# A change to a kernel

A Trainium2 kernel in Tile. Each change is traced through the code before it is run; then its result is given, and at the end why.

## The inputs

From the reference program:

~~~python
D_MODEL = 1024
BATCH = 1
SEQ = 256
DEPTH = 1
PLE_DIM = 256
ATTN_HEADS = 8
HEAD_DIM = 64
ATTN_WIDTH = ATTN_HEADS * HEAD_DIM
MOBA_BLOCK = 256
MOBA_TOPK = 3
Q_CHUNK = 128
REL_BUCKETS = 32
REL_MAX_DIST = 128
SSM_WIDTH = 512
SSM_GROUP = 16
SSM_GROUPS = SSM_WIDTH // SSM_GROUP
SSM_STATE = 64
DT_MIN = 1e-3
DT_MAX = 1e-1
IN_SIZES = (ATTN_WIDTH, ATTN_WIDTH, ATTN_WIDTH, ATTN_WIDTH,
            SSM_WIDTH, SSM_WIDTH,
            D_MODEL, D_MODEL)
IN_WIDTH = sum(IN_SIZES)
IN_SPLITS = tuple(int(s) for s in np.cumsum(IN_SIZES)[:-1])
DEEPNORM_ALPHA = (2.0 * DEPTH) ** 0.25
DEEPNORM_BETA = (8.0 * DEPTH) ** -0.25
LN_EPS = 1e-5
kernel_name = "moba_s5_gated_hybrid_deepnorm"
_drawn_inputs = setup_inputs
def setup_inputs(seed: int = 0) -> dict:
    key = jax.random.key(seed)
    ks = jax.random.split(key, 20)
    f32 = jnp.float32
    def nrm(k, shape, scale):
        return scale * jax.random.normal(k, shape, f32)
    n = jnp.arange(SSM_STATE, dtype=f32)
    return {
        'x': nrm(ks[0], (BATCH, SEQ, D_MODEL), 1.0),
        'p': nrm(ks[1], (DEPTH, BATCH, SEQ, PLE_DIM), 1.0),
        'w_in': nrm(ks[2], (DEPTH, D_MODEL, IN_WIDTH), D_MODEL ** -0.5),
        'w_attn_proj': nrm(ks[3], (DEPTH, ATTN_WIDTH, D_MODEL), ATTN_WIDTH ** -0.5),
        'w_ssm_proj': nrm(ks[4], (DEPTH, SSM_WIDTH, D_MODEL), SSM_WIDTH ** -0.5),
        'w_out': nrm(ks[5], (DEPTH, D_MODEL, D_MODEL), DEEPNORM_BETA * D_MODEL ** -0.5),
        'ssm_a_re': -0.5 * jnp.exp(nrm(ks[6], (DEPTH, SSM_GROUPS, SSM_STATE), 0.05)),
        'ssm_a_im': math.pi * n + nrm(ks[7], (DEPTH, SSM_GROUPS, SSM_STATE), 0.01),
        'ssm_log_dt': jax.random.uniform(ks[8], (DEPTH, SSM_GROUPS), f32,
                                         math.log(DT_MIN), math.log(DT_MAX)),
        'ssm_b_re': nrm(ks[9], (DEPTH, SSM_GROUPS, SSM_STATE, SSM_GROUP), (2 * SSM_GROUP) ** -0.5),
        'ssm_b_im': nrm(ks[10], (DEPTH, SSM_GROUPS, SSM_STATE, SSM_GROUP), (2 * SSM_GROUP) ** -0.5),
        'ssm_c_re': nrm(ks[11], (DEPTH, SSM_GROUPS, SSM_GROUP, SSM_STATE), SSM_STATE ** -0.5),
        'ssm_c_im': nrm(ks[12], (DEPTH, SSM_GROUPS, SSM_GROUP, SSM_STATE), SSM_STATE ** -0.5),
        'ssm_d': nrm(ks[13], (DEPTH, SSM_WIDTH), 1.0),
        'w_glu': nrm(ks[14], (DEPTH, SSM_WIDTH, 2 * SSM_WIDTH), SSM_WIDTH ** -0.5),
        'w_ple_gate': nrm(ks[15], (DEPTH, D_MODEL, D_MODEL), D_MODEL ** -0.5),
        'w_ple_proj': nrm(ks[16], (DEPTH, PLE_DIM, D_MODEL), PLE_DIM ** -0.5),
        'ln_g': 1.0 + nrm(ks[17], (DEPTH, D_MODEL), 0.02),
        'ln_b': nrm(ks[18], (DEPTH, D_MODEL), 0.02),
        'rel_bias': nrm(ks[19], (REL_BUCKETS, ATTN_HEADS), 0.5),
    }
def setup_inputs(seed=0):
    import zlib
    import numpy as np
    out = dict(_drawn_inputs(seed))
    spreads = {}
    factors = {'ssm_a_re': 64.0,
     'ssm_a_im': 64.0,
     'ssm_log_dt': 64.0,
     'ssm_b_re': 64.0,
     'ssm_b_im': 64.0,
     'ssm_c_re': 64.0,
     'ssm_c_im': 64.0,
     'ln_g': 8.237,
     'ln_b': 8.331,
     'rel_bias': 4.79}
    for name, (base, spread) in spreads.items():
        noise = np.random.default_rng([zlib.crc32(name.encode()), seed]).standard_normal(out[name].shape)
        drawn = base * np.exp(spread * noise) if base else spread * noise
        out[name] = __import__('jax').numpy.asarray(drawn.astype(out[name].dtype))
    for name, factor in factors.items():
        out[name] = (out[name] * factor).astype(out[name].dtype)
    return out
~~~

## The kernel

This version passes the check below.

~~~python
import math
from contextlib import ExitStack
import numpy as np
import concourse.bass as bass
import concourse.tile as tile
from concourse import mybir
from concourse._compat import with_exitstack
F32 = mybir.dt.float32
F32R = mybir.dt.float32r
BF16 = mybir.dt.bfloat16
I32 = mybir.dt.int32
AF = mybir.ActivationFunctionType
ALU = mybir.AluOpType
AX = mybir.AxisListType
P = 128
S = 256
D = 1024
KD = D // P
H = 8
L = 4
NJ = S // L
GP = 16
NPH = 5 + NJ
ALPHA = 2.0 ** 0.25
EPS = 1e-5
NEG = -1.0e30
NWARM = 9
MAGIC = 12582912.0
LOG2E = 1.4426950408889634
LN2_HI = 0.693359375
LN2_LO = -2.12194440e-4
TP1 = 6.28125
TP2 = float((np.float32(2 * math.pi - TP1).view(np.uint32) & np.uint32(0xFFFFF000)).view(np.float32))
TP3 = 2 * math.pi - TP1 - TP2
INV2PI = 1.0 / (2 * math.pi)
TWO_PI = float(np.nextafter(np.float32(2 * math.pi), np.float32(0)))
C_ID, C_MK, C_J, C_OH = 0, P, P + 8, P + 8 + NPH
C_W = C_OH + 384
def bc(ap, axis, n):
    dims = [list(d) for d in ap.ap]
    dims.insert(axis, [0, n])
    return bass.AP(tensor=ap.tensor, offset=ap.offset, ap=dims)
@with_exitstack
def hybrid_layer_kernel(ctx: ExitStack, tc, xT, x, pT, w_in, w_ap, w_sp, w_out, par, bp, cp,
                        dsk, w_glu, w_pg, w_pp, lng, lnb, relb, cst, out):
    nc = tc.nc
    V, A, G, PE = nc.vector, nc.scalar, nc.gpsimd, nc.tensor
    pool = ctx.enter_context(tc.tile_pool(name="sb", bufs=1))
    ps = ctx.enter_context(tc.tile_pool(name="ps", bufs=1, space=bass.MemoryType.PSUM))
    dr = ctx.enter_context(tc.tile_pool(name="dr", bufs=1, space=bass.MemoryType.DRAM))
    cnt = [0]
    def T(shape, tag, dt=F32, bufs=1, nm=None):
        cnt[0] += 1
        return pool.tile(list(shape), dt, name=f"{nm or tag}_{cnt[0]}", tag=tag, bufs=bufs)
    def PS(tag, bufs):
        cnt[0] += 1
        return ps.tile([P, 512], F32, name=f"{tag}_{cnt[0]}", tag=tag, bufs=bufs)
    def acc():
        return PS("acc", 4)
    def aux():
        return PS("aux", 4)
    cs = T([P, C_W], "cst")
    ident = cs[:, C_ID:C_ID + P]
    mask = cs[:, C_MK:C_MK + 8]
    jmul = cs[:, C_J:C_J + NPH]
    onehot = cs[0:33, C_OH:C_OH + 384]
    NRAW, NHI, NLO = 5, 3, 3
    units = []
    def add_units(w, k, c0, n):
        v = w.rearrange("(k p) n -> p k n", p=P)
        for k0 in range(0, k // P, 2):
            units.append(v[:, k0:k0 + 2, c0:c0 + n])
    COL = dict(q=0, k=512, v=1024, za=1536, u=2048, zs=2560, ga=3072, gs=4096)
    raw, hi, lo = {}, {}, {}
    st = dict(load=0, split=0)
    def load_next(pieces=1):
        i = st["load"]
        if i >= len(units):
            return
        st["load"] += 1
        t = T([P, 2, 512], "raw", bufs=NRAW)
        for k in range(pieces):
            w = 2 // pieces
            nc.sync.dma_start(t[:, k * w:k * w + w], units[i][:, k * w:k * w + w])
        raw[i] = t
    tail_w = {}
    def split_next(pieces=1):
        i = st["split"]
        if i >= len(units):
            return
        st["split"] += 1
        r = raw.pop(i)
        j = i - (len(units) - 4)
        if j < 0:
            h = T([P, 2, 512], "whi", F32R, NHI)
            l = T([P, 2, 512], "wlo", F32R, NLO)
        else:
            if j == 0:
                tail_w.update(h0=T([P, 2, 2, 512], "xh", F32R), h1=T([P, 2, 2, 512], "xl", F32R),
                              l0=T([P, 2, 2, 512], "tb", F32R), l1=T([P, 2, 2, 512], "sc", F32R))
            h, l = tail_w[f"h{j // 2}"][:, j % 2], tail_w[f"l{j // 2}"][:, j % 2]
        for k in range(pieces):
            w = 2 // pieces
            sl = slice(k * w, k * w + w)
            A.activation(h[:, sl], r[:, sl], AF.Copy)
            V.tensor_sub(l[:, sl], r[:, sl], h[:, sl].bitcast(F32))
        hi[i], lo[i] = h, l
    def mm(o, a, b, start, stop):
        return PE.matmul(o, a, b, start=start, stop=stop, skip_group_check=True)
    add_units(w_in, D, COL["u"], 512)
    add_units(w_in, D, COL["za"], 512)
    add_units(w_in, D, COL["zs"], 512)
    add_units(w_in, D, COL["q"], 512)
    add_units(w_in, D, COL["k"], 512)
    add_units(w_in, D, COL["v"], 512)
    for n in range(2):
        add_units(w_in, D, COL["ga"] + 512 * n, 512)
    for n in range(2):
        add_units(w_in, D, COL["gs"] + 512 * n, 512)
    for n in range(2):
        add_units(w_ap, 512, 512 * n, 512)
    for n in range(2):
        add_units(w_glu, 512, 512 * n, 512)
    for n in range(2):
        add_units(w_pg, D, 512 * n, 512)
    for n in range(2):
        add_units(w_pp, 256, 512 * n, 512)
    for n in range(2):
        add_units(w_sp, 512, 512 * n, 512)
    wo = w_out.rearrange("(k p) n -> p k n", p=P)
    for k0 in (0, 4):
        for n in range(2):
            for kk in (0, 2):
                units.append(wo[:, k0 + kk:k0 + kk + 2, 512 * n:512 * n + 512])
    ctx.enter_context(tc.manual_schedule(engines={mybir.EngineType.PE}))
    wz = T([P, 512], "B0", BF16)
    V.memset(wz, 0.0)
    wp = aux()
    for _ in range(NWARM):
        mm(wp, wz[:, 0:P], wz, True, True)
    nc.scalar.preload_act_table_set("silu_and_others")
    xh = T([P, KD, S], "xh", F32R)
    xl = T([P, KD, S], "xl", F32R)
    xs = T([P, KD, S], "sc")
    pr = T([P, 3, GP], "par")
    for c in range(4):
        t = T([P, 2, 512], "raw", bufs=NRAW)
        raw[c] = t
        for k in range(2):
            kk = 2 * c + k
            nc.sync.dma_start(t[:, k], units[c][:, k])
            nc.sync.dma_start(xs[:, kk], xT[:, kk])
            A.activation(xh[:, kk], xs[:, kk], AF.Copy)
            V.tensor_sub(xl[:, kk], xs[:, kk], xh[:, kk].bitcast(F32))
        if c < 2:
            split_next(2)
        if c == 0:
            nc.sync.dma_start(pr, par)
    st["load"] = 4
    load_next()
    nc.sync.dma_start(cs, cst)
    br = T([P, 2, GP, 16], "brw")
    nc.sync.dma_start(br, bp)
    cr = T([P, 2, GP, 16], "crw")
    nc.sync.dma_start(cr, cp)
    dk = T([P, 4], "dk")
    rb = T([33, 8], "rb")
    V.memset(rb, NEG)
    ptr = T([P, 2, S], "Ct")
    ph = T([P, 2, S], "ph", F32R)
    pl = T([P, 2, S], "pl", F32R)
    def small_loads():
        nc.sync.dma_start(dk, dsk)
        nc.sync.dma_start(rb[0:32, :], relb)
        nc.sync.dma_start(ptr, pT)
        G.tensor_scalar(ph, ptr, 1.0, None, op0=ALU.mult)
        G.tensor_sub(pl, ptr, ph.bitcast(F32))
    qT = T([P, 4, S], "qT")
    kT = T([P, 4, S], "kT")
    vN = T([P, 2, 512], "vN")
    zaT = T([P, 4, S], "zaT")
    zs = T([P, 2, 512], "zs")
    ta = {}
    def sm(nm, w=1, dt=F32):
        sh = [P, GP] if w == 1 else [P, GP, w]
        return T(sh, nm, dt)
    st5 = {}
    def expm(x, nm):
        xc = sm(nm + "xc")
        V.tensor_scalar(xc, x, -88.0, 88.0, op0=ALU.max, op1=ALU.min)
        t = sm(nm + "t")
        V.tensor_scalar(t, xc, LOG2E, MAGIC + 127.0, op0=ALU.mult, op1=ALU.add)
        kf = sm(nm + "k")
        V.tensor_scalar(kf, t, MAGIC + 127.0, None, op0=ALU.subtract)
        r = sm(nm + "r")
        V.scalar_tensor_tensor(r, kf, -LN2_HI, xc, op0=ALU.mult, op1=ALU.add)
        V.scalar_tensor_tensor(r, kf, -LN2_LO, r, op0=ALU.mult, op1=ALU.add)
        p2 = sm(nm + "p")
        V.tensor_scalar(p2.bitcast(I32), t.bitcast(I32), 23, None, op0=ALU.logical_shift_left)
        q = sm(nm + "q")
        V.tensor_scalar(q, r, 1.0 / 5040, None, op0=ALU.mult)
        for c in (1.0 / 720, 1.0 / 120, 1.0 / 24, 1.0 / 6, 0.5, 1.0):
            V.scalar_tensor_tensor(q, q, c, r, op0=ALU.add, op1=ALU.mult)
        return p2, q
    are, aim, ldt = pr[:, 0, :], pr[:, 1, :], pr[:, 2, :]
    hpi = T([P, 1], "hpi")
    V.memset(hpi, math.pi / 2)
    def s5_scalars():
        p2, q = expm(ldt, "e1")
        dt = sm("dt")
        V.scalar_tensor_tensor(dt, q, 1.0, p2, op0=ALU.add, op1=ALU.mult)
        xa = sm("xa")
        V.tensor_mul(xa, dt, are)
        ang = sm("ang")
        V.tensor_mul(ang, dt, aim)
        p2, q = expm(xa, "e2")
        em1 = sm("em1")
        V.tensor_mul(em1, p2, q)
        V.scalar_tensor_tensor(em1, p2, -1.0, em1, op0=ALU.add, op1=ALU.add)
        mg = sm("mg", 5)
        V.memset(mg[:, :, 0], 1.0)
        V.scalar_tensor_tensor(mg[:, :, 1], q, 1.0, p2, op0=ALU.add, op1=ALU.mult)
        V.tensor_mul(mg[:, :, 2], mg[:, :, 1], mg[:, :, 1])
        V.tensor_mul(mg[:, :, 3], mg[:, :, 2], mg[:, :, 1])
        V.tensor_mul(mg[:, :, 4], mg[:, :, 2], mg[:, :, 2])
        st5.update(em1=em1, mg=mg, ang=ang)
    def s5_angles():
        ang = st5["ang"]
        n = sm("an")
        V.tensor_scalar(n, ang, INV2PI, MAGIC, op0=ALU.mult, op1=ALU.add)
        V.tensor_scalar(n, n, MAGIC, None, op0=ALU.subtract)
        r = sm("ar")
        V.scalar_tensor_tensor(r, n, -TP1, ang, op0=ALU.mult, op1=ALU.add)
        V.scalar_tensor_tensor(r, n, -TP2, r, op0=ALU.mult, op1=ALU.add)
        V.scalar_tensor_tensor(r, n, -TP3, r, op0=ALU.mult, op1=ALU.add)
        fh = sm("fh")
        V.tensor_scalar(fh, r, INV2PI, 1536.0, op0=ALU.mult, op1=ALU.add)
        V.tensor_scalar(fh, fh, 1536.0, None, op0=ALU.subtract)
        fl = sm("fl")
        V.scalar_tensor_tensor(fl, fh, -TP1, r, op0=ALU.mult, op1=ALU.add)
        V.scalar_tensor_tensor(fl, fh, -TP2, fl, op0=ALU.mult, op1=ALU.add)
        V.scalar_tensor_tensor(fl, fh, -TP3, fl, op0=ALU.mult, op1=ALU.add)
        V.tensor_scalar(fl, fl, INV2PI, None, op0=ALU.mult)
        hr = sm("hr")
        V.tensor_scalar(hr, r, 0.5, None, op0=ALU.mult)
        st5.update(fh=fh, fl=fl, hr=hr)
    def s5_phases():
        fh, fl = st5["fh"], st5["fl"]
        d = sm("A0", NPH)
        l = sm("A1", NPH)
        jb = bc(jmul, 1, GP)
        G.tensor_mul(d, bc(fh, 2, NPH), jb)
        V.tensor_mul(l, bc(fl, 2, NPH), jb)
        n = sm("B0", NPH)
        V.tensor_add(n, d, l)
        V.tensor_scalar(n, n, MAGIC, MAGIC, op0=ALU.add, op1=ALU.subtract)
        V.tensor_sub(d, d, n)
        V.tensor_add(d, d, l)
        si = sm("sn", NPH)
        co = sm("co", NPH)
        ab = sm("B1", NPH)
        V.scalar_tensor_tensor(ab, d, -1.0, d, op0=ALU.mult, op1=ALU.max)
        hs = sm("hs")
        A.activation(si, d, AF.Sin, scale=TWO_PI)
        A.activation(co, ab, AF.Sin, scale=-TWO_PI, bias=hpi)
        A.activation(hs, st5["hr"], AF.Sin)
        st5.update(si=si, co=co, hs=hs)
    def s5_abar():
        si, co, hs, mg, em1 = (st5[k] for k in ("si", "co", "hs", "mg", "em1"))
        ar = sm("Ar", 5)
        ai = sm("Ai", 5)
        V.tensor_mul(ar, mg, co[:, :, 0:5])
        V.tensor_mul(ai, mg, si[:, :, 0:5])
        nr = sm("nr")
        V.scalar_tensor_tensor(nr, hs, -2.0, hs, op0=ALU.mult, op1=ALU.mult)
        V.tensor_mul(nr, nr, mg[:, :, 1])
        V.tensor_add(nr, nr, em1)
        ni = ai[:, :, 1]
        den = sm("den")
        t = sm("dent")
        V.tensor_mul(den, are, are)
        V.tensor_mul(t, aim, aim)
        V.tensor_add(den, den, t)
        V.reciprocal(den, den)
        fr = sm("fr")
        fi = sm("fi")
        V.tensor_mul(fr, nr, are)
        V.tensor_mul(t, ni, aim)
        V.tensor_add(fr, fr, t)
        V.tensor_mul(fr, fr, den)
        V.tensor_mul(fi, ni, are)
        V.tensor_mul(t, nr, aim)
        V.tensor_sub(fi, fi, t)
        V.tensor_mul(fi, fi, den)
        b = sm("bb", 32).rearrange("p g (r c) -> p r g c", r=2)
        t2 = sm("bt", 16)
        frb, fib = bc(fr, 2, 16), bc(fi, 2, 16)
        V.tensor_mul(b[:, 0], br[:, 0], frb)
        V.tensor_mul(t2, br[:, 1], fib)
        V.tensor_sub(b[:, 0], b[:, 0], t2)
        V.tensor_mul(b[:, 1], br[:, 1], frb)
        V.tensor_mul(t2, br[:, 0], fib)
        V.tensor_add(b[:, 1], b[:, 1], t2)
        bd = T([P, 2, GP, 32], "Bbd")
        G.memset(bd, 0.0)
        for g2 in range(2):
            rw = slice(64 * g2, 64 * g2 + 64)
            G.tensor_scalar(bd[rw, :, :, 16 * g2:16 * g2 + 16], b[rw], 1.0, None, op0=ALU.mult)
        st5.update(Ar=ar, Ai=ai, b=b, bd=bd)
    def s5_bt(part):
        b = st5["b"]
        o = st5[f"Bt{part}"] = T([P, 8, 2, 4, 16], f"A{part}")
        t = T([P, 2, 8, 4, 16], f"B{part}")
        for r in range(2):
            g = slice(8 * r, 8 * r + 8)
            ar = bc(st5["Ar"][:, g, 0:4], 3, 16)
            ai = bc(st5["Ai"][:, g, 0:4], 3, 16)
            b0, b1 = bc(b[:, part, g], 2, 4), bc(b[:, 1 - part, g], 2, 4)
            e = (G, V)[part]
            e.tensor_mul(o[:, :, r], b0, ar)
            e.tensor_mul(t[:, r], b1, ai)
            (e.tensor_add if part else e.tensor_sub)(o[:, :, r], o[:, :, r], t[:, r])
    def s5_btT(part):
        src = st5[f"Bt{part}"]
        dst = T([P, 8, P], f"BT{part}")
        for hf in range(2):
            p_ = aux()
            for i in range(4):
                gpp = 4 * hf + i
                PE.transpose(p_[:, i * P:(i + 1) * P],
                             src[:, gpp].rearrange("p r n c -> p (r n c)"), ident)
            A.activation(dst[:, 4 * hf:4 * hf + 4, :].rearrange("p a b -> p (a b)"), p_, AF.Copy)
        st5[f"BT{part}"] = dst
    def s5_ca(part):
        ar = bc(st5["Ar"], 3, 16)
        ai = bc(st5["Ai"], 3, 16)
        c0, c1 = bc(cr[:, 0], 2, 5), bc(cr[:, 1], 2, 5)
        if part == 0:
            o = st5["CA0"] = T([P, GP, 5, 16], "C0")
            t = T([P, GP, 5, 16], "Ct")
            G.tensor_mul(o, c0, ar)
            G.tensor_mul(t, c1, ai)
            G.tensor_sub(o, o, t)
        else:
            n_ = T([P, 2, GP, 16], "bb", nm="ncr")
            G.tensor_scalar(n_, cr, -1.0, None, op0=ALU.mult)
            o = st5["CA1"] = T([P, GP, 5, 16], "C1")
            t = T([P, GP, 5, 16], "Ct")
            G.tensor_mul(o, bc(n_[:, 1], 2, 5), ar)
            G.tensor_mul(t, bc(n_[:, 0], 2, 5), ai)
            G.tensor_add(o, o, t)
    def s5_kbm(hf):
        if hf == 0:
            st5["kp"] = aux()
        p_ = st5["kp"]
        bd = st5["bd"]
        for t in range(2 * hf, 2 * hf + 2):
            for gpt in range(4):
                gp = 4 * t + gpt
                for part in range(2):
                    mm(p_[32 * gpt:32 * gpt + 32, 64 * t:64 * t + 64], bd[:, part, gp, :],
                       st5[f"CA{part}"][:, gp, 0:4, :].rearrange("p n c -> p (n c)"),
                       part == 0, part == 1)
    def s5_kbd():
        p_ = st5["kp"]
        kb = st5["Kbd"] = T([P, 4, 4, P], "Kbd")
        V.tensor_tensor(out=kb.rearrange("p t u (g c) -> p (t u) g c", c=16),
                        in0=bc(p_[:, 0:256].rearrange("p (tu c) -> p tu c", c=16), 2, 8),
                        in1=bc(bc(mask, 1, 16), 3, 16), op=ALU.mult)
        for t in range(4):
            V.scalar_tensor_tensor(kb[:, t, 0, :], ident, dk[:, t:t + 1], kb[:, t, 0, :],
                                   op0=ALU.mult, op1=ALU.add)
    def s5_cabd(part):
        o = st5[f"CAb{part}"] = T([P, GP, 4, 32], f"CAb{part}")
        G.memset(o, 0.0)
        for g2 in range(2):
            rw = slice(64 * g2, 64 * g2 + 64)
            A.activation(o[rw, :, :, 16 * g2:16 * g2 + 16], st5[f"CA{part}"][rw, :, 1:5, :], AF.Copy)
    uT = T([P, 4, L, NJ], "uT")
    U = T([P, 8, 2, NJ], "U")
    scr = dr.tile([512, L, NJ], F32, name="scr_u")
    def s5_bounce():
        nc.sync.dma_start(scr.rearrange("(t q) l j -> q t (l j)", q=P),
                            uT.rearrange("q t l j -> q t (l j)"))
        v = scr.rearrange("(r m c) l j -> r l c m j", r=2, c=16)
        for r in range(2):
            for l in range(L):
                b0 = 64 * r + 16 * (L - 1 - l)
                nc.sync.dma_start(U[b0:b0 + 16].rearrange("c a g j -> c (a g) j"), v[r, l])
    def s5_xm(part, hf):
        if hf == 0:
            st5["xo"] = [aux(), aux()]
        o = st5["xo"]
        for gpp in range(4 * hf, 4 * hf + 4):
            for r in range(2):
                rw = slice(64 * r, 64 * r + 64)
                for g2 in range(2):
                    co = slice(64 * g2, 64 * g2 + 64)
                    mm(o[r][co, 64 * gpp:64 * gpp + 64], st5[f"BT{part}"][rw, gpp, co],
                       U[rw, gpp, g2, :], True, True)
    def s5_x(part):
        o = st5["xo"]
        if part == 0:
            st5["Xr"] = T([P, GP, NJ], "A0")
            st5["Xi"] = T([P, GP, NJ], "A1")
            G.memset(st5["Xr"][:, :, 0:1], 0.0)
            G.memset(st5["Xi"][:, :, 0:1], 0.0)
        for r in range(2):
            g = slice(8 * r, 8 * r + 8)
            x_ = o[r].rearrange("p (m j) -> p m j", j=NJ)[:, :, 0:NJ - 1]
            c, s = st5["co"][:, g, 6:5 + NJ], st5["si"][:, g, 6:5 + NJ]
            xr, xi = st5["Xr"][:, g, 1:NJ], st5["Xi"][:, g, 1:NJ]
            if part == 0:
                V.tensor_mul(xr, x_, c)
                V.tensor_mul(xi, x_, s)
            else:
                t0 = T([P, 8, NJ], "B0")[:, :, 1:NJ]
                t1 = T([P, 8, NJ], "B1")[:, :, 1:NJ]
                V.tensor_mul(t0, x_, s)
                G.tensor_add(xr, xr, t0)
                V.tensor_mul(t1, x_, c)
                G.tensor_sub(xi, t1, xi)
    def s5_scan():
        m4 = T([P, GP, NJ], "B0")
        G.tensor_scalar(m4[:, :, 1:NJ], bc(st5["mg"][:, :, 4], 2, NJ - 1), 1.0, None, op0=ALU.mult)
        G.memset(m4[:, :, 0:1], 0.0)
        f = "p g j -> p (g j)"
        for k in ("Xr", "Xi"):
            V.tensor_tensor_scan(st5[k].rearrange(f), m4.rearrange(f), st5[k].rearrange(f), 0.0,
                                 op0=ALU.mult, op1=ALU.add)
    def s5_h(hf):
        if hf == 0:
            st5["Hr"] = T([P, GP, NJ], "BT0")
            st5["Hi"] = T([P, GP, NJ], "BT1")
        g = slice(8 * hf, 8 * hf + 8)
        c = st5["co"][:, g, 5:5 + NJ]
        s = st5["si"][:, g, 5:5 + NJ]
        xr, xi = st5["Xr"][:, g], st5["Xi"][:, g]
        hr, hi_ = st5["Hr"][:, g], st5["Hi"][:, g]
        t0 = T([P, 8, NJ], "B1")
        V.tensor_mul(hr, xr, c)
        V.tensor_mul(t0, xi, s)
        G.tensor_sub(hr, hr, t0)
        t1 = T([P, 8, NJ], "Ct")
        V.tensor_mul(hi_, xi, c)
        V.tensor_mul(t1, xr, s)
        G.tensor_add(hi_, hi_, t1)
    yh = []
    yl = []
    def s5_yt(t):
        p_ = st5[f"yp{t}"] = aux()
        kb = st5["Kbd"]
        for tau in range(4):
            n = (4 - tau) * NJ
            mm(p_[:, tau * NJ:4 * NJ], kb[:, t, tau, :],
               uT[:, t, 0:4 - tau, :].rearrange("p l j -> p (l j)"), tau == 0, False)
    def s5_y(t):
        p_ = st5[f"yp{t}"]
        for l in range(L):
            for gpt in range(4):
                gp = 4 * t + gpt
                for part, hk in ((0, "Hr"), (1, "Hi")):
                    mm(p_[32 * gpt:32 * gpt + 32, l * NJ:(l + 1) * NJ],
                       st5[f"CAb{part}"][:, gp, l, :], st5[hk][:, gp, :], False, l == 3 and part == 1)
        if t == 0:
            st5["y"] = T([P, 4, S], "U")
            yh.append(T([P, 4, S], "sn", F32R))
            yl.append(T([P, 4, S], "co", F32R))
        y = st5["y"]
        A.activation(y[:, t, :].rearrange("p (j l) -> p l j", l=L),
                     p_[:, 0:256].rearrange("p (l j) -> p l j", l=L), AF.Gelu)
        A.activation(yh[0][:, t, :], y[:, t, :], AF.Copy)
        V.tensor_sub(yl[0][:, t, :], y[:, t, :], yh[0][:, t, :].bitcast(F32))
    tb = T([P, H, 256], "tb")
    sc = T([P, H, 384], "sc")
    nmx = T([P, H, 2], "nmx")
    sm_ = T([P, H, 2], "sms")
    def a_bias():
        p_ = aux()
        mm(p_[0:8, 0:384], rb, onehot, True, True)
        r8 = T([8, 384], "pt", bufs=2)
        A.activation(r8, p_[0:8, 0:384], AF.Copy)
        rs = dr.tile([8, 384], F32, name="scr_r")
        nc.sync.dma_start(rs, r8)
        nc.sync.dma_start(tb, bass.AP(tensor=rs.tensor, offset=rs.offset,
                                        ap=[[1, P], [384, H], [1, 256]]))
    def rev(h, last, n):
        a = tb[:, h, :]
        return bass.AP(tensor=a.tensor, offset=a.offset + last, ap=[list(a.ap[0]), [-1, n]])
    def a_scores(hp):
        b = [aux(), aux()]
        for q in range(2):
            for i in range(2):
                rw = slice(64 * i, 64 * i + 64)
                if q == 0:
                    mm(b[i][:, 0:128], qT[rw, hp, 0:128], kT[rw, hp, 0:128], True, True)
                else:
                    mm(b[i][:, 128:384], qT[rw, hp, 128:256], kT[rw, hp, :], True, True)
        for q in range(2):
            for i in range(2):
                h = 2 * hp + i
                sl, last, n = ((slice(0, 128), 127, 128), (slice(128, 384), 255, 256))[q]
                V.tensor_tensor_reduce(out=sc[:, h, sl], in0=b[i][:, sl], in1=rev(h, last, n),
                                       scale=1.0, scalar=-3.0e38, op0=ALU.add, op1=ALU.max,
                                       accum_out=nmx[:, h, q:q + 1])
    def a_exp(h):
        if h % 4 == 0:
            V.tensor_scalar(nmx[:, h:h + 4], nmx[:, h:h + 4], -1.0, None, op0=ALU.mult)
        A.activation(sc[:, h, 0:128], sc[:, h, 0:128], AF.Exp, bias=nmx[:, h, 0:1],
                     accum_out=sm_[:, h, 0:1])
        A.activation(sc[:, h, 128:384], sc[:, h, 128:384], AF.Exp, bias=nmx[:, h, 1:2],
                     accum_out=sm_[:, h, 1:2])
        if h % 4 == 3:
            V.reciprocal(sm_[:, h - 3:h + 1], sm_[:, h - 3:h + 1])
            for g in range(h - 3, h + 1):
                G.tensor_scalar(sc[:, g, 0:128], sc[:, g, 0:128], sm_[:, g, 0:1], None, op0=ALU.mult)
                G.tensor_scalar(sc[:, g, 128:384], sc[:, g, 128:384], sm_[:, g, 1:2], None, op0=ALU.mult)
    aT = {}
    def a_tr(h):
        p_ = aux()
        PE.transpose(p_[:, 0:128], sc[:, h, 0:128], ident)
        PE.transpose(p_[:, 128:256], sc[:, h, 128:256], ident)
        PE.transpose(p_[:, 256:384], sc[:, h, 256:384], ident)
        t = aT[h] = T([P, 384], "pt", bufs=2)
        A.activation(t, p_[:, 0:384], AF.Copy)
    gh, gl = [], []
    def a_out(hp):
        p_ = aux()
        for i in range(2):
            h = 2 * hp + i
            t = aT[h]
            rw = slice(64 * i, 64 * i + 64)
            mm(p_[rw, 0:256], vN[:, 0, 64 * h:64 * h + 64], t[:, 0:256], True, False)
            mm(p_[rw, 128:256], vN[:, 1, 64 * h:64 * h + 64], t[:, 256:384], False, True)
        if hp == 0:
            gh.append(T([P, 4, S], "qT", F32R))
            gl.append(T([P, 4, S], "kT", F32R))
        g = T([P, S], "gf", bufs=2)
        V.scalar_tensor_tensor(g, p_[:, 0:256], 0.5, zaT[:, hp, :], op0=ALU.mult, op1=ALU.mult)
        A.activation(gh[0][:, hp, :], g, AF.Copy)
        V.tensor_sub(gl[0][:, hp, :], g, gh[0][:, hp, :].bitcast(F32))
    steps = []
    def t_chunk(nk, xop, evac):
        st_ = {}
        def step(i, k0, first, last):
            def f(u):
                if first:
                    st_["a"] = [acc(), acc()]
                xh_, xl_ = xop()
                for k in range(2):
                    kk = k0 + k
                    for a_, b_, z in ((hi[u], xh_, 0), (hi[u], xl_, 1), (lo[u], xh_, 2)):
                        for m in range(4):
                            o = st_["a"][m // 2][:, 256 * (m % 2):256 * (m % 2) + 256]
                            mm(o, a_[:, k, m * P:(m + 1) * P], b_[:, kk, :],
                               first and k == 0 and z == 0 and m % 2 == 0,
                               last and k == 1 and z == 2)
            return f
        for i in range(nk // 2):
            steps.append([step(i, 2 * i, i == 0, i == nk // 2 - 1), None])
        steps[-1][1] = lambda: evac(st_["a"])
    def n_chunk(nk, xop, evac, st_=None, ks=None, tot=None):
        st_ = {} if st_ is None else st_
        ks = list(range(0, nk, 2)) if ks is None else ks
        tot = nk if tot is None else tot
        def step(k0):
            def f(u):
                if k0 == 0:
                    st_["a"] = [acc(), acc()]
                xh_, xl_ = xop()
                for k in range(2):
                    kk = k0 + k
                    for s in range(2):
                        sl = slice(P * s, P * s + P)
                        o = st_["a"][s]
                        mm(o, xh_[:, kk, sl], hi[u][:, k, :], kk == 0, False)
                        mm(o, xl_[:, kk, sl], hi[u][:, k, :], False, False)
                        mm(o, xh_[:, kk, sl], lo[u][:, k, :], False, kk == tot - 1)
            return f
        for k0 in ks:
            steps.append([step(k0), None])
        steps[-1][1] = lambda: evac(st_["a"])
    xop = lambda: (xh, xl)
    def ev_u(a):
        for m in range(4):
            A.activation(uT[:, m], a[m // 2][:, 256 * (m % 2):256 * (m % 2) + 256]
                         .rearrange("p (j l) -> p l j", l=L), AF.Copy)
    def ev_za(a):
        for i in range(2):
            z = zaT[:, 2 * i:2 * i + 2, :].rearrange("p a s -> p (a s)")
            A.activation(z, a[i], AF.Tanh, scale=0.5)
            V.scalar_tensor_tensor(z, z, 1.0, a[i], op0=ALU.add, op1=ALU.mult)
    def ev_zs(a):
        for s in range(2):
            A.activation(zs[:, s, :], a[s], AF.Tanh, scale=0.5)
            V.scalar_tensor_tensor(zs[:, s, :], zs[:, s, :], 1.0, a[s], op0=ALU.add, op1=ALU.mult)
    def ev_q(a):
        for i in range(2):
            A.activation(qT[:, 2 * i:2 * i + 2, :].rearrange("p a s -> p (a s)"), a[i], AF.Copy,
                         scale=0.125)
    def ev_k(a):
        for i in range(2):
            A.activation(kT[:, 2 * i:2 * i + 2, :].rearrange("p a s -> p (a s)"), a[i], AF.Copy)
    def ev_v(a):
        for s in range(2):
            A.activation(vN[:, s, :], a[s], AF.Copy)
    late = {}
    def ev_tanh(get):
        def f(a):
            t = get()
            for s in range(2):
                A.activation(t[:, s, :], a[s], AF.Tanh, scale=0.5)
        return f
    def new(key, tag, shape=(P, 2, 512), dt=F32):
        def f():
            late[key] = T(shape, tag, dt, nm=key)
            return late[key]
        return f
    t_chunk(8, xop, ev_u)
    t_chunk(8, xop, ev_za)
    t_chunk(8, xop, ev_zs)
    t_chunk(8, xop, ev_q)
    t_chunk(8, xop, ev_k)
    n_chunk(8, xop, ev_v)
    t_chunk(8, xop, ev_tanh(lambda: ta.setdefault(0, T([P, 2, 512], "Bbd"))))
    t_chunk(8, xop, ev_tanh(lambda: ta.setdefault(1, T([P, 2, 512], "A0"))))
    t_chunk(8, xop, ev_tanh(new("ts0", "C0")))
    t_chunk(8, xop, ev_tanh(new("ts1", "C1")))
    def ev_ya(n):
        def f(a):
            for s in range(2):
                V.scalar_tensor_tensor(ta[n][:, s, :], ta[n][:, s, :], 1.0, a[s],
                                       op0=ALU.add, op1=ALU.mult)
        return f
    for n in range(2):
        t_chunk(4, lambda: (gh[0], gl[0]), ev_ya(n))
    def ev_glu(n):
        def f(a):
            if n == 0:
                g = late["ga"] = T([P, 2, 512], "uT", nm="gluA")
                for s in range(2):
                    A.activation(g[:, s, :], a[s], AF.Copy, scale=0.25)
            else:
                g = late["gb"] = T([P, 2, 512], "U", nm="gluB")
                for s in range(2):
                    A.activation(g[:, s, :], a[s], AF.Tanh, scale=0.5)
                    V.scalar_tensor_tensor(g[:, s, :], g[:, s, :], 1.0, late["ga"][:, s, :],
                                           op0=ALU.add, op1=ALU.mult)
                    V.tensor_mul(g[:, s, :], g[:, s, :], zs[:, s, :])
                late["sh"] = T([P, 4, S], "Ct", F32R, nm="sh")
                late["sl"] = T([P, 4, S], "A1", F32R, nm="sl")
                for s in range(2):
                    h_ = late["sh"][:, 2 * s:2 * s + 2, :].rearrange("p k s -> p (k s)")
                    A.activation(h_, g[:, s, :], AF.Copy)
                    V.tensor_sub(late["sl"][:, 2 * s:2 * s + 2, :].rearrange("p k s -> p (k s)"),
                                 g[:, s, :], h_.bitcast(F32))
        return f
    for n in range(2):
        t_chunk(4, lambda: (yh[0], yl[0]), ev_glu(n))
    n_chunk(8, xop, ev_tanh(new("tg0", "CAb0", (P, 2, 512))))
    n_chunk(8, xop, ev_tanh(new("tg1", "CAb1", (P, 2, 512))))
    def ev_pp(n):
        def f(a):
            tg = late[f"tg{n}"]
            xb = late["xb"]
            for s in range(2):
                G.tensor_scalar(tg[:, s, :], tg[:, s, :], 0.5, 0.5, op0=ALU.mult, op1=ALU.add)
                V.tensor_mul(tg[:, s, :], tg[:, s, :], a[s])
                G.tensor_add(xb[:, s, 512 * n:512 * n + 512], xb[:, s, 512 * n:512 * n + 512],
                             tg[:, s, :])
        return f
    for n in range(2):
        n_chunk(2, lambda: (ph, pl), ev_pp(n))
    def ev_ys(n):
        def f(a):
            t = late[f"ts{n}"]
            mh = late[f"mh{n}"] = T([P, 4, S], ("BT0", "qT")[n], F32R)
            ml = late[f"ml{n}"] = T([P, 4, S], ("BT1", "kT")[n], F32R)
            for s in range(2):
                V.scalar_tensor_tensor(t[:, s, :], t[:, s, :], 1.0, a[s], op0=ALU.add, op1=ALU.mult)
                V.tensor_add(ta[n][:, s, :], ta[n][:, s, :], t[:, s, :])
                h_ = mh[:, 2 * s:2 * s + 2, :].rearrange("p k s -> p (k s)")
                l_ = ml[:, 2 * s:2 * s + 2, :].rearrange("p k s -> p (k s)")
                A.activation(h_, ta[n][:, s, :], AF.Copy, scale=0.5)
                V.scalar_tensor_tensor(l_, ta[n][:, s, :], 0.5, h_.bitcast(F32), op0=ALU.mult,
                                       op1=ALU.subtract)
        return f
    for n in range(2):
        t_chunk(4, lambda: (late["sh"], late["sl"]), ev_ys(n))
    nmain = len(steps)
    def load_x():
        late["xb"] = T([P, 2, D], "Kbd", nm="xb")
        nc.sync.dma_start(late["xb"], x.rearrange("(s p) d -> p s d", p=P))
        for s in range(2):
            G.tensor_scalar(late["xb"][:, s, :], late["xb"][:, s, :], ALPHA, None, op0=ALU.mult)
        late["g"] = T([P, D], "B0", nm="lng")
        late["b"] = T([P, D], "B1", nm="lnb")
        nc.sync.dma_start(late["g"], bass.AP(tensor=lng.tensor, offset=lng.offset, ap=[[0, P], [1, D]]))
        nc.sync.dma_start(late["b"], bass.AP(tensor=lnb.tensor, offset=lnb.offset, ap=[[0, P], [1, D]]))
        late["eps"] = T([P, 1], "eps")
        V.memset(late["eps"], EPS)
    order = {
        0: [s5_scalars, s5_angles, s5_phases],
        1: [s5_abar], 3: [small_loads],
        2: [lambda: s5_bt(0), lambda: s5_bt(1)],
        4: [s5_bounce, a_bias],
        5: [lambda: s5_ca(0), lambda: s5_ca(1)],
        12: [lambda: s5_cabd(0), lambda: s5_cabd(1)],
        44: [load_x],
    }
    def at(i, *f):
        order.setdefault(i, []).extend(f)
    at(14, lambda: s5_btT(0))
    at(15, lambda: s5_btT(1))
    at(17, lambda: s5_xm(0, 0))
    at(18, lambda: s5_xm(0, 1), lambda: s5_x(0))
    at(19, lambda: s5_xm(1, 0))
    at(20, lambda: s5_xm(1, 1), lambda: s5_x(1), s5_scan, lambda: s5_h(0), lambda: s5_h(1))
    for hp in range(4):
        at(21 + hp, lambda hp=hp: a_scores(hp))
        at(23 + hp, lambda hp=hp: a_exp(2 * hp), lambda hp=hp: a_exp(2 * hp + 1))
    at(26, lambda: s5_kbm(0))
    at(27, lambda: s5_kbm(1), s5_kbd)
    for hp in range(4):
        at(27 + hp, lambda hp=hp: a_tr(2 * hp), lambda hp=hp: a_tr(2 * hp + 1))
        at(28 + hp, lambda hp=hp: a_out(hp))
    for t in range(4):
        at(33 + 2 * t, lambda t=t: s5_yt(t))
        at(34 + 2 * t, lambda t=t: s5_y(t))
    pend = None
    for i, (f, ev) in enumerate(steps):
        with tc.high_priority():
            load_next()
            if pend is not None:
                pend()
                pend = None
            split_next()
        f(i)
        for fn in order.pop(i, []):
            fn()
        pend = ev
    pend()
    assert not order
    yo = [[acc(), acc()], [acc(), acc()]]
    yo2 = aux()
    def wo_mm(u, kk, n, s, c0=0, c1=512, pin=False):
        sl = slice(P * s, P * s + P)
        o = (yo2 if c0 else yo[s][n])[:, 0:c1 - c0]
        for k in range(2):
            k_ = kk + k
            mh, ml = late[f"mh{k_ // 4}"], late[f"ml{k_ // 4}"]
            h_, l_ = hi[u][:, k, c0:c1], lo[u][:, k, c0:c1]
            ins = mm(o, mh[:, k_ % 4, sl], h_, k_ == 0, False)
            if pin:
                tc.keep_in_program_order(ins)
                pin = False
            mm(o, ml[:, k_ % 4, sl], h_, False, False)
            mm(o, mh[:, k_ % 4, sl], l_, False, k_ == 7)
    xb = late["xb"]
    stat = [T([P, 4, 6], f"st{s}") for s in range(2)]
    mv = [T([P, 2], f"mv{s}") for s in range(2)]
    rs = [T([P, 1], f"rs{s}") for s in range(2)]
    nm = [T([P, 1], f"nm{s}") for s in range(2)]
    def ln_in(s, n, c0=0, c1=512):
        sl = slice(512 * n + c0, 512 * n + c1)
        V.tensor_tensor(out=xb[:, s, sl], in0=(yo2 if c0 else yo[s][n])[:, 0:c1 - c0], in1=xb[:, s, sl], op=ALU.add)
        for c in range(512 * n + c0, 512 * n + c1, 256):
            V.bn_stats(out=stat[s][:, c // 256, :], in_=xb[:, s, c:c + 256])
    def ln_out(s):
        V.bn_aggr(out=mv[s], in_=stat[s])
        A.activation(rs[s], mv[s][:, 1:2], AF.Sqrt, bias=late["eps"])
        first = True
        for sl in (slice(0, 512), slice(512, 768)):
            V.scalar_tensor_tensor(xb[:, s, sl], xb[:, s, sl], mv[s][:, 0:1], late["g"][:, sl],
                                   op0=ALU.subtract, op1=ALU.mult)
            if first:
                first = False
                V.reciprocal(rs[s], rs[s])
                V.scalar_tensor_tensor(nm[s], mv[s][:, 0:1], -1.0, rs[s], op0=ALU.mult, op1=ALU.mult)
                sp = slice(768, 1024)
                A.activation(xb[:, s, sp], xb[:, s, sp], AF.Identity, scale=rs[s], bias=nm[s])
                G.tensor_mul(xb[:, s, sp], xb[:, s, sp], late["g"][:, sp])
                G.tensor_add(xb[:, s, sp], xb[:, s, sp], late["b"][:, sp])
            V.scalar_tensor_tensor(xb[:, s, sl], xb[:, s, sl], rs[s], late["b"][:, sl],
                                   op0=ALU.mult, op1=ALU.add)
            nc.sync.dma_start(out[P * s:P * s + P, sl], xb[:, s, sl])
        nc.scalar.dma_start(out[P * s:P * s + P, sp], xb[:, s, sp])
    def wo_seq(kks, *a):
        pin = True
        for uu, kk in kks:
            wo_mm(uu, kk, *a, pin=pin)
            pin = False
    u = nmain
    for n in range(2):
        for kk in (0, 2):
            load_next()
            split_next()
            wo_mm(u, kk, n, 0)
            if n:
                wo_mm(u, kk, n, 1, 0, 256)
                wo_mm(u, kk, n, 1, 256, 512)
            else:
                wo_mm(u, kk, n, 1)
            u += 1
    load_next()
    split_next()
    split_next()
    for n in range(2):
        wo_seq([(u + 2 * n, 4), (u + 2 * n + 1, 6)], n, 0)
        ln_in(0, n)
    ln_out(0)
    wo_seq([(u, 4), (u + 1, 6)], 0, 1)
    ln_in(1, 0)
    for c in (0, 256):
        wo_seq([(u + 2, 4), (u + 3, 6)], 1, 1, c, c + 256)
        ln_in(1, 1, c, c + 256)
    ln_out(1)
def _constants():
    c = np.zeros((P, C_W), np.float32)
    c[:, C_ID:C_ID + P] = np.eye(P, dtype=np.float32)
    c[:, C_MK:C_MK + 8] = (np.arange(P)[:, None] // 16 == np.arange(8)[None]).astype(np.float32)
    c[:, C_J:C_J + NPH] = np.concatenate([np.arange(5), L * np.arange(NJ)]).astype(np.float32)
    for j in range(384):
        d = j - 127
        if d < 0:
            b = 32
        elif d < 16:
            b = d
        else:
            b = min(31, 16 + int(math.log(d / 16) / math.log(8) * 16))
        c[b, C_OH + j] = 1.0
    return c
def _layout(i):
    a = lambda t: np.ascontiguousarray(np.asarray(t))
    x = a(i["x"])[0]
    gp = lambda t: t.reshape(GP, P).T
    ldt = np.broadcast_to(a(i["ssm_log_dt"])[0][:, None], (32, 64))
    par = np.stack([gp(a(i["ssm_a_re"])[0]), gp(a(i["ssm_a_im"])[0]), gp(ldt)], axis=1)
    gb = lambda t: t.reshape(GP, P, 16).transpose(1, 0, 2)
    bp = np.stack([gb(a(i["ssm_b_re"])[0]), gb(a(i["ssm_b_im"])[0])], axis=1)
    gc = lambda t: gb(t.transpose(0, 2, 1))
    cp = np.stack([gc(a(i["ssm_c_re"])[0]), gc(a(i["ssm_c_im"])[0])], axis=1)
    return dict(
        xT=a(x.T.reshape(KD, P, S).transpose(1, 0, 2)), x=a(x),
        pT=a(a(i["p"])[0, 0].T.reshape(2, P, S).transpose(1, 0, 2)),
        w_in=a(i["w_in"])[0], w_ap=a(i["w_attn_proj"])[0], w_sp=a(i["w_ssm_proj"])[0],
        w_out=a(i["w_out"])[0], par=a(par), bp=a(bp), cp=a(cp),
        dsk=a(a(i["ssm_d"])[0].reshape(4, P).T), w_glu=a(i["w_glu"])[0],
        w_pg=a(i["w_ple_gate"])[0], w_pp=a(i["w_ple_proj"])[0],
        lng=a(i["ln_g"]), lnb=a(i["ln_b"]), relb=a(i["rel_bias"]), cst=_constants())
def kernel(**inputs):
    import concourse.bacc as _bacc
    from concourse.bass_utils import run_bass_kernel_spmd as _run
    nc = _bacc.Bacc("TRN2", target_bir_lowering=False, num_devices=1)
    arrays = {f"in_{k}": v for k, v in _layout(inputs).items()}
    args = [nc.dram_tensor(k, v.shape, mybir.dt.from_np(v.dtype), kind="ExternalInput").ap()
            for k, v in arrays.items()]
    args.append(nc.dram_tensor("out_x", (S, D), F32, kind="ExternalOutput").ap())
    with tile.TileContext(nc, schedule_with_timeline_sim=True) as tc:
        hybrid_layer_kernel(tc, *args)
    r = _run(nc, [arrays], core_ids=[0])
    return r.results[0]["out_x"].reshape(1, S, D)
~~~

## The check

Each version is built for the chip and then run in the instruction-level simulator with its race detector on. The run must end, and the outputs must be finite and agree with the reference within bounds. A version can fail by a data race, a semaphore race, a deadlock, NaN or inf, wrong values, a read of memory that it has not written, or a refusal by the build. The simulator fills memory that was never written with NaN and refuses most reads of bytes that still belong to an earlier tile. Tile gives a tile its slot at its first write; tiles of one tag take their slots in the order in which the code first writes them, while other ready work may be reordered; a deadlock over slots is found when the kernel is built.

## Change 1, to the kernel above

~~~diff
--- before.py
+++ after.py
@@ -171,7 +171,6 @@
     pl = T([P, 2, S], "pl", F32R)
     def small_loads():
         nc.sync.dma_start(dk, dsk)
-        nc.sync.dma_start(rb[0:32, :], relb)
         nc.sync.dma_start(ptr, pT)
         G.tensor_scalar(ph, ptr, 1.0, None, op0=ALU.mult)
         G.tensor_sub(pl, ptr, ph.bitcast(F32))
@@ -477,6 +476,7 @@
     sm_ = T([P, H, 2], "sms")
     def a_bias():
         p_ = aux()
+        nc.sync.dma_start(rb[0:32, :], relb)
         mm(p_[0:8, 0:384], rb, onehot, True, True)
         r8 = T([8, 384], "pt", bufs=2)
         A.activation(r8, p_[0:8, 0:384], AF.Copy)
@@ -699,34 +699,39 @@
         nc.sync.dma_start(late["b"], bass.AP(tensor=lnb.tensor, offset=lnb.offset, ap=[[0, P], [1, D]]))
         late["eps"] = T([P, 1], "eps")
         V.memset(late["eps"], EPS)
-    order = {
-        0: [s5_scalars, s5_angles, s5_phases],
-        1: [s5_abar], 3: [small_loads],
-        2: [lambda: s5_bt(0), lambda: s5_bt(1)],
-        4: [s5_bounce, a_bias],
-        5: [lambda: s5_ca(0), lambda: s5_ca(1)],
-        12: [lambda: s5_cabd(0), lambda: s5_cabd(1)],
-        44: [load_x],
-    }
+    order = {}
     def at(i, *f):
         order.setdefault(i, []).extend(f)
-    at(14, lambda: s5_btT(0))
-    at(15, lambda: s5_btT(1))
-    at(17, lambda: s5_xm(0, 0))
-    at(18, lambda: s5_xm(0, 1), lambda: s5_x(0))
-    at(19, lambda: s5_xm(1, 0))
-    at(20, lambda: s5_xm(1, 1), lambda: s5_x(1), s5_scan, lambda: s5_h(0), lambda: s5_h(1))
+    def hp_(f):
+        def g():
+            with tc.high_priority():
+                f()
+        return g
+    at(0, *[hp_(f) for f in (s5_scalars, s5_angles, s5_phases)])
+    at(1, hp_(s5_abar))
+    at(2, lambda: s5_bt(0), lambda: s5_bt(1))
+    at(4, s5_bounce)
+    at(5, a_bias, lambda: s5_ca(0), lambda: s5_ca(1))
+    at(6, small_loads)
+    at(12, lambda: s5_cabd(0), lambda: s5_cabd(1))
+    at(16, lambda: s5_btT(0))
+    at(17, lambda: s5_btT(1))
+    at(19, lambda: s5_xm(0, 0))
+    at(20, lambda: s5_xm(0, 1), lambda: s5_x(0))
+    at(21, lambda: s5_xm(1, 0))
+    at(22, lambda: s5_xm(1, 1), lambda: s5_x(1), s5_scan, lambda: s5_h(0), lambda: s5_h(1))
     for hp in range(4):
-        at(21 + hp, lambda hp=hp: a_scores(hp))
-        at(23 + hp, lambda hp=hp: a_exp(2 * hp), lambda hp=hp: a_exp(2 * hp + 1))
-    at(26, lambda: s5_kbm(0))
-    at(27, lambda: s5_kbm(1), s5_kbd)
+        at(23 + hp, lambda hp=hp: a_scores(hp))
+        at(24 + hp, lambda hp=hp: a_exp(2 * hp), lambda hp=hp: a_exp(2 * hp + 1))
+    at(27, lambda: s5_kbm(0))
+    at(28, lambda: s5_kbm(1), s5_kbd)
     for hp in range(4):
-        at(27 + hp, lambda hp=hp: a_tr(2 * hp), lambda hp=hp: a_tr(2 * hp + 1))
-        at(28 + hp, lambda hp=hp: a_out(hp))
+        at(29 + hp, lambda hp=hp: a_tr(2 * hp), lambda hp=hp: a_tr(2 * hp + 1))
+        at(30 + hp, lambda hp=hp: a_out(hp))
     for t in range(4):
-        at(33 + 2 * t, lambda t=t: s5_yt(t))
-        at(34 + 2 * t, lambda t=t: s5_y(t))
+        at(34 + 2 * t, lambda t=t: s5_yt(t))
+        at(35 + 2 * t, lambda t=t: s5_y(t))
+    at(44, load_x)
     pend = None
     for i, (f, ev) in enumerate(steps):
         with tc.high_priority():
~~~

### Trace

1. The diff, in its order.
 - `small_loads` loses `nc.sync.dma_start(rb[0:32, :], relb)`. Touches tag "rb".
 - `a_bias` gains that DMA ahead of its matmul.
 - The literal `order` becomes `at` calls. `s5_scalars`, `s5_angles`, `s5_phases` and `s5_abar` are wrapped in `tc.high_priority()`.
 - `a_bias` moves 4 to 5 and `small_loads` 3 to 6 (tags "Ct", "ph", "pl", "dk").
 - `s5_btT` moves to 16 and 17, `s5_xm`/`s5_x`/`s5_h` to 19..22 (tags A0, A1, BT0, BT1, aux banks).
 - `a_scores` moves from 21+hp to 23+hp, `a_exp` from 23+hp to 24+hp (tiles `sc`, `nmx`, `sm_`).
 - `s5_kbm` moves to 27 and 28 (tags Bbd, C0, C1, Kbd). `a_tr` goes to 29+hp, `a_out` to 30+hp, `s5_yt` to 34+2t, `s5_y` to 35+2t. `load_x` stays at 44.

2. Who writes `rb` before `mm(p_[0:8, 0:384], rb, onehot, True, True)`? `V.memset(rb, NEG)` writes all 33 rows in the prologue, then the DMA overwrites rows 0..31, now two lines above the matmul. Row 32 keeps NEG. Tile tracks the overlap and places the waits. Closed.

3. `ptr` has tag "Ct" with one buffer. `s5_ca(0)` and `s5_ca(1)` now write their "Ct" tiles at step 5, and `ptr` is first written at step 6. Does the early `tile()` call matter? The slot is given at first write, so the sequence is ca0, ca1, `ptr`, then `t1` of `s5_h` at 22, then "sh" at 48. Each earlier tile has its readers in the code before the next first write. `ph` and `pl` are read by the pp chunks at steps 56 and 57, and `dk` at 28. Closed.

4. The chunks: u 0-3, za 4-7, zs 8-11, q 12-15, k 16-19, v 20-23, ga 24-31, gs 32-39, ap 40-43, glu 44-47. The evacuation of a chunk runs at the start of the following step: `ev_q` at 16, `ev_k` at 20, `ev_v` at 24. Scores at 23 find `qT` and `kT` written; `a_out(0)` at 30 finds `vN`. `gh` takes tag "qT" at 30, after the last score at 26. Closed.

5. Tags A0 and A1: `Bt0` and `Bt1` are read at 16 and 17, and `Xr` and `Xi` are first written at 20. BT0 and BT1 are last read at 21, and `Hr` and `Hi` take them at 22. U is last read at 21, and `y` takes it at 35. `sn` and `co` are last read at 22, and `yh`/`yl` take them at 35. The aux banks: two for `xo` at 19, two more at 21, all evacuated by 22, before the scores allocate. `kp` is taken at 27 and consumed by `s5_kbd` at 28; four banks suffice. Closed.

6. Tag Bbd: `bd` is read by `s5_kbm(1)` at step 28, formerly 27. `ta[0]` has tag "Bbd" too, and its first write is the tanh of the ga0 chunk. That evacuation is issued by `pend()` at the start of step 28, before `s5_kbm(1)` in the code. Does this make a cycle? The tanh must wait for the release of `bd`, which needs the PE matmuls of `s5_kbm(1)`. PE runs in program order: `f(28)` comes first and takes two "acc" banks. Four exist; ga0 holds two and the v chunk's two are free after `ev_v`, so `f(28)` needs nothing from the tanh. Its weights come from splits on ACT, which other ready work may carry past the waiting tanh. `s5_kbm(1)` needs `bd`, CA0, CA1 and `kp`, all independent of `ta[0]`. The ga0 banks are needed again only at step 32. There is no cycle in the printed dependencies; the tanh is only later.

7. The rest of the late moves: `s5_y(3)` falls at 41 and `yh` is first read at 44. `s5_yt(3)` at 40 is the last reader of `uT` and Kbd; "uT" is retaken at 46 and "Kbd" by `load_x` at 44. CAb0 is last read at 41 and retaken at 52. C0 and C1 are last read at 28 and retaken at 36 and 40. `gh` is complete at 33 and read from 40. At step 30 the list is `a_out(0)`, `a_tr(2)`, `a_tr(3)`, so the two "pt" slots are read before they are retaken. Closed.

8. Scores against exps. The loop appends in order of hp: hp=0 gives 23: `a_scores(0)` and 24: `a_exp(0)`, `a_exp(1)`. hp=1 gives 24: `a_scores(1)`, appended after those, and 25: `a_exp(2)`, `a_exp(3)`. Step 24 therefore runs `a_exp(0)`, `a_exp(1)`, `a_scores(1)`. Does `a_exp(0)` touch only head 0? No: `if h % 4 == 0: V.tensor_scalar(nmx[:, h:h + 4], nmx[:, h:h + 4], -1.0, ...)` reads heads 0..3.

9. Who has written `nmx[:, 2:4]` by then? The only producer is `accum_out=nmx[:, h, q:q + 1]` in `a_scores(hp)`, with h = 2*hp + i. `a_scores(0)` fills heads 0 and 1. Heads 2 and 3 come from `a_scores(1)`, which follows in the code. No memset covers `nmx`, and its tag "nmx" has no other tile. Before the change, scores(1) was at 22 and `a_exp(0)` at 23. So four floats per partition are read unwritten. Can the scheduler repair it by running scores(1) first? No: the negation overlaps the bytes that scores(1) writes, so the traced order holds as a write-after-read.

10. The same at hp=2: step 26 runs `a_exp(4)`, `a_exp(5)`, then `a_scores(3)`, and the negation of heads 4..7 reads heads 6 and 7 unwritten. Afterwards scores(1) overwrites heads 2 and 3 with positive maxima. The bias is then +max instead of -max; with scores of modest size the division by the sum cancels it, so the values would mostly stay finite and close. The NaN bytes themselves are overwritten before any exp uses them. The decisive event is thus the read, not the final output.

11. `tc.high_priority()` around the S5 head changes priority and no operand. No new space is used.

12. Weighing: the read of `nmx[:, 2:4]` in the first negation is certain on every schedule and nothing earlier fails. The Bbd delay and the +max bias rank below it. Because the simulator fills those bytes with NaN, the report could be worded as NaN on the way, but the fault is a read of never-written memory.

Verdict before the run: it reads memory that it has not written, or goes out of bounds (chance of passing: 4 in 100).

### Result

The version read memory that it had not written, or went out of bounds.

~~~text
RuntimeError: Attempt to read data for sbuf tensor nmx_34_157 (id: 38) accessed memory that's partially uninitialized
~~~

## Trying a fix

Steps 8 and 9 of the trace found this. The message's `nmx_34_157` is tile `nmx`; "partially uninitialized" fits the negation in `a_exp(0)` over heads 0..3 with only heads 0 and 1 scored. Step 10 gives the same slip for heads 6 and 7.

~~~diff
--- before.py
+++ after.py
@@ -723,5 +723,5 @@
     for hp in range(4):
         at(23 + hp, lambda hp=hp: a_scores(hp))
-        at(24 + hp, lambda hp=hp: a_exp(2 * hp), lambda hp=hp: a_exp(2 * hp + 1))
+        at(25 + hp, lambda hp=hp: a_exp(2 * hp), lambda hp=hp: a_exp(2 * hp + 1))
     at(27, lambda: s5_kbm(0))
     at(28, lambda: s5_kbm(1), s5_kbd)
~~~

`a_exp(0)` falls at 25 after `a_scores(1)` at 24, and `a_exp(4)` at 27 after `a_scores(3)` at 26. The last exps fall at 28, before `a_tr(4)` at 31; `a_exp(3)` at 26 precedes `a_tr(0)` at 29. No tile is added. The late release of `bd` did not stop the build before. What remains is a slot cycle in the new order or a fault hidden behind this read; both look unlikely. Chance of passing: 91 in 100.

The patched version passed the check.

The run confirms the cure; the patched version was not run on a chip. The one line puts `a_exp(0)` after `a_scores(1)` and `a_exp(4)` after `a_scores(3)`, so heads 6 and 7 are mended too. It gives up the one-step distance between scores and exps that the change introduced and restores the earlier two. Appending each step's scores ahead of its exps would also have put the writes first, untested here.

## Why change 1 failed

The deciding rule, that every byte a VectorE `tensor_scalar` reads must have been written, is the checker's. Before the change `a_exp` came two steps after `a_scores`, which protected the same line.

On a chip (not run), the unwritten bytes are overwritten by later scores before any Exp uses them. Heads 2, 3, 6 and 7 would however get the maximum un-negated as bias. The normalisation cancels that unless Exp overflows, or a far negative maximum makes every term of a row underflow, so harm depends on score size, which no run shows.

The trace in hindsight. The forecast was right, and by the real cause; steps 8 and 9 decided it.

Step 2 is false in "now two lines above the matmul": the DMA is the line directly above. Step 5 is false in "BT0 and BT1 are last read at 21": BT0 is last read at 20 and BT1 at 22, by `s5_xm(1, 1)`. It is false too in "U is last read at 21", which is also 22. The conclusions hold, since `s5_h` follows in the same list and `y` comes at 35.

Step 6 leaned on a scheduler guess ("other ready work may carry past"). It was unneeded, as two units are split in the prologue, so unit 28 is split at step 26. The patched version keeps `s5_kbm(1)` at 28 and passed, which settles that doubt for the build. The un-negated bias of step 10 is gone there.

To carry over. When a change moves pipelined per-pair stages closer together, check any batched operation that fires on the first item against how many items its producer has finished, counting the order of appends within a shared step.
